# A change to a kernel

A Trainium2 kernel in raw Bass for eight cores. Each change is traced through the code before it is run; then its result is given, and at the end why.

## The inputs

From the reference program:

~~~python
D_MODEL = 1024
BATCH = 8
SEQ = 2048
DEPTH = 1
DEC_BATCH = 128
DEC_SEQ = 1
PAST_LEN = 16384
PAGE_SIZE = 128
PLE_DIM = 256
MIX_WIDTH = D_MODEL
GLA_HEADS = 4
GLA_WIDTH = MIX_WIDTH // 2
GLA_DV = GLA_WIDTH // GLA_HEADS
GLA_DK = GLA_DV // 2
GLA_RANK = 16
GLA_GATE_NORM = 16.0
GLA_CHUNK = 64
CONV_WIDTH = MIX_WIDTH - GLA_WIDTH
CONV_GROUPS = 8
CONV_K = 3
D_FF = ((8 * D_MODEL // 3 + 127) // 128) * 128
EPS = 1e-6
N_NORMS = 8
SPLIT_SIZES = (GLA_HEADS * GLA_DK, GLA_HEADS * GLA_DK, GLA_WIDTH, GLA_WIDTH, GLA_RANK, CONV_WIDTH, CONV_WIDTH, CONV_WIDTH)
IN_COLS = sum(SPLIT_SIZES)
kernel_name = "hymba_gla_shortconv_macaron_decoder_step"
def setup_inputs(seed: int = 0) -> dict:
    key = jax.random.key(seed)
    ks = jax.random.split(key, 24)
    nrm = lambda k, shape, scale: jax.random.normal(k, shape, jnp.float32) * scale
    D = D_MODEL
    return {
        "x_prompt": nrm(ks[0], (BATCH, SEQ, D), 1.0),
        "x_sample": nrm(ks[1], (DEC_BATCH, DEC_SEQ, D), 1.0),
        "state_gla": nrm(ks[2], (DEPTH, DEC_BATCH, GLA_HEADS, GLA_DK, GLA_DV), 1.0),
        "state_conv": nrm(ks[3], (DEPTH, DEC_BATCH, CONV_K - 1, CONV_WIDTH), 1.0),
        "p_prompt": nrm(ks[4], (DEPTH, BATCH, SEQ, PLE_DIM), 1.0),
        "p_sample": nrm(ks[5], (DEPTH, DEC_BATCH, DEC_SEQ, PLE_DIM), 1.0),
        "norm_g": 1.0 + nrm(ks[6], (DEPTH, N_NORMS, D), 0.05),
        "w_in": nrm(ks[7], (DEPTH, D, IN_COLS), D ** -0.5),
        "w_gate_up": nrm(ks[8], (DEPTH, GLA_RANK, GLA_HEADS * GLA_DK), GLA_RANK ** -0.5),
        "b_gate": nrm(ks[9], (DEPTH, GLA_HEADS * GLA_DK), 0.1),
        "gla_norm_g": 1.0 + nrm(ks[10], (DEPTH, GLA_DV), 0.05),
        "conv_w": nrm(ks[11], (DEPTH, CONV_K, CONV_WIDTH), CONV_K ** -0.5),
        "w_out": nrm(ks[12], (DEPTH, MIX_WIDTH, D), MIX_WIDTH ** -0.5),
        "ffn1_gate": nrm(ks[13], (DEPTH, D, D_FF), D ** -0.5),
        "ffn1_up": nrm(ks[14], (DEPTH, D, D_FF), D ** -0.5),
        "ffn1_down": nrm(ks[15], (DEPTH, D_FF, D), D_FF ** -0.5),
        "ffn2_gate": nrm(ks[16], (DEPTH, D, D_FF), D ** -0.5),
        "ffn2_up": nrm(ks[17], (DEPTH, D, D_FF), D ** -0.5),
        "ffn2_down": nrm(ks[18], (DEPTH, D_FF, D), D_FF ** -0.5),
        "w_ple_proj": nrm(ks[19], (DEPTH, PLE_DIM, D), PLE_DIM ** -0.5),
        "w_ple_gate": nrm(ks[20], (DEPTH, D, D), D ** -0.5),
    }
~~~

## The kernel

This version passes the check below. Parts that the changes do not touch are left out, as marked.

~~~python
import contextlib
import numpy as np
import concourse.bass as bass
import concourse.mybir as mybir
from concourse.bass_utils import run_bass_kernel_spmd
F32 = mybir.dt.float32
F32R = mybir.dt.float32r
AF = mybir.ActivationFunctionType
ALU = mybir.AluOpType
NCORES = 8
D = 1024
SEQ = 2048
NS = 16
DFF = 2816
NJ = DFF // 128
PLE = 256
EPS = 1e-6
NTOK = SEQ + NS
TILES = [344] * 6
AHEAD = 6.0
RUN = 20.0
NWS = 20
COMPUTE = ("pe", "act", "dve", "pool")
C_ID, C_MK, C_ONE, C_EPS = 0, 128, 256, 384
C_W = 392
C_OD, C_OV, C_UN, C_LN, C_NI = 0, 128, 256, 384, 512
CR_W = 640
class Ref:
    __slots__ = ("base", "lo", "hi", "ap")
    def __init__(self, base, lo, hi, ap):
        self.base, self.lo, self.hi, self.ap = base, lo, hi, ap
class Buf:
    def __init__(self, name, t, P, W):
        self.name, self.t, self.P, self.W = name, t, P, W
    def v(self, lo, hi, p0=0, p1=None, r=False, a=None, sl=None):
        p1 = self.P if p1 is None else p1
        ap = self.t[p0:p1, lo:hi]
        if r:
            ap = ap.bitcast(F32R)
        if a is not None:
            ap = ap.rearrange("p (a b) -> p a b", a=a)
            if sl is not None:
                ap = ap[:, :, sl[0]:sl[1]]
        return Ref(self.name, lo, hi, ap)
class Prog:
    def __init__(self, nc, stack):
        self.nc, self.stack = nc, stack
        self.streams = {e: [] for e in ("pe", "act", "dve", "pool", "sp")}
        self.seq = {e: 0 for e in COMPUTE}
        self.esem = {e: stack.enter_context(nc.semaphore("s_" + e)) for e in COMPUTE}
        self.dsem, self.dcount = {}, {}
        self.known = {e: {} for e in self.streams}
        self.recs = {}
# ... lines 54 to 56 left out
        self.free = {e: 0.0 for e in self.streams}
        self.link = 0.0
        self.table = None
    def sbuf(self, name, P, W):
        t = self.stack.enter_context(self.nc.sbuf_tensor("sb_" + name, [P, W], F32))
        return Buf(name, t, P, W)
    def psum(self, name):
        t = self.stack.enter_context(self.nc.psum_tensor("ps_" + name, [128, 512], F32))
        self.psum_names.add(name)
        return Buf(name, t, 128, 512)
    def _deps_read(self, r, deps, eng):
        ps = r.base in self.psum_names
        for rec in self.recs.get(r.base, []):
            if ps or (rec[0] < r.hi and r.lo < rec[1]):
                if rec[2] is not None:
                    deps.add(rec[2])
                if ps:
                    for k_, v_ in rec[3].items():
                        if not (k_[0] == "e" and k_[1] == eng):
                            deps.add((k_[0], k_[1], v_))
    def _deps_write(self, w, deps):
        ps = w.base in self.psum_names
        for rec in self.recs.get(w.base, []):
            if ps or (rec[0] < w.hi and w.lo < rec[1]):
                if rec[2] is not None:
                    deps.add(rec[2])
                for k_, v_ in rec[3].items():
                    deps.add((k_[0], k_[1], v_))
    def _reg_read(self, r, tok):
        covered = False
        for rec in self.recs.setdefault(r.base, []):
            if rec[0] < r.hi and r.lo < rec[1]:
                k_ = (tok[0], tok[1])
                rec[3][k_] = max(rec[3].get(k_, 0), tok[2])
                covered = True
        if not covered:
            self.recs[r.base].append([r.lo, r.hi, None, {(tok[0], tok[1]): tok[2]}])
    def _reg_write(self, w, tok):
        lst = self.recs.setdefault(w.base, [])
        lst[:] = [rec for rec in lst if not (w.lo <= rec[0] and rec[1] <= w.hi)]
        lst.append([w.lo, w.hi, tok, {}])
    def ready(self, eng, reads, writes):
        deps = set()
        for r in reads:
            self._deps_read(r, deps, eng)
        for w in writes:
            self._deps_write(w, deps)
        return max([self.done.get(d, 0.0) for d in deps if not (d[0] == "e" and d[1] == eng == "pe")] + [0.0]) + 0.1
    def op(self, eng, fn, reads=(), writes=(), dma=None, ndma=1, is_output=False, dur=None, table=None):
        deps = set()
        for r in reads:
            self._deps_read(r, deps, eng)
        for w in writes:
            self._deps_write(w, deps)
        if dma is None:
            self.seq[eng] += 1
            tok = ("e", eng, self.seq[eng])
        else:
            if dma not in self.dsem:
                self.dsem[dma] = self.stack.enter_context(self.nc.semaphore("d_" + dma))
# ... lines 117 to 144 left out
        for key, val in need.items():
# ... lines 146 to 154 left out
    def finish_waits(self, eng="sp"):
        need = {}
        for d in self.out_tokens:
            key = (d[0], d[1])
            need[key] = max(need.get(key, 0), d[2])
        self.streams[eng].append((sorted(need.items()), None, None, 0))
    def emit(self, block):
        prog = self
        def sem(key):
            return prog.esem[key[1]] if key[0] == "e" else prog.dsem[key[1]]
        def run(engname, e):
            for waits, fn, tok, ndma in prog.streams[engname]:
                for key, val in waits:
                    e.wait_ge(sem(key), val)
                if fn is None:
                    continue
                res = fn(e)
                if tok[0] == "e":
                    ins = res[-1] if isinstance(res, (list, tuple)) else res
                    ins.then_inc(prog.esem[tok[1]], 1)
                else:
                    lst = res if isinstance(res, (list, tuple)) else [res]
                    assert len(lst) == ndma
                    for ins in lst:
                        ins.then_inc(prog.dsem[tok[1]], 16)
        @block.tensor
        def _(e):
            run("pe", e)
        @block.scalar
        def _(e):
            run("act", e)
        @block.vector
        def _(e):
            run("dve", e)
        @block.gpsimd
        def _(e):
            run("pool", e)
        @block.sync
        def _(e):
            run("sp", e)
class Tile:
    def __init__(self, idx, t0, n, ns):
        self.idx, self.t0, self.n, self.ns = idx, t0, n, ns
        self.npr = n - ns
        self.chunks = []
        lo = 0
# ... lines 201 to 204 left out
        o = {}
        o["om"] = 0
        o["E"] = 8 * n
        o["kt"] = 10 * n
# ... lines 209 to 211 left out
        o["sp"] = 18 * n
        o["kz"] = 16 * n + max(512 * len(self.chunks), 2 * n + 256 * len(self.chunks))
        o["p"] = 8 * n
        self.o = o
        self.words = max(NJ * n, o["kz"] + 512)
class Stream:
    def __init__(self, name, h, xn, W, rs, rq, sq, sb):
        self.name, self.h, self.xn, self.W, self.rs, self.rq, self.sq, self.sb = name, h, xn, W, rs, rq, sq, sb
        self.wi = 0
        self.rT = None
        self.tasks = []
        self.pin = None
        self.uc = None
        self.rel = 0
        self.nsq = 0
        self.work = 0.0
        self.end = 0.0
        self.stage = 0
def build_program():
    nc = bass.Bass("TRN2", target_bir_lowering=False)
    def din(name, shape):
        return nc.dram_tensor(name, list(shape), F32, kind="ExternalInput").ap()
    def dout(name, shape):
        return nc.dram_tensor(name, list(shape), F32, kind="ExternalOutput").ap()
# ... lines 236 to 256 left out
    y_d = dout("y", (D, NTOK))
    glap_d = dout("gla_p", (2, 128, 128))
    convp_d = dout("conv_p", (2, 512))
    glas_d = dout("gla_s", (2, 128, NS * 128))
    convs_d = dout("conv_s", (NS, 1024))
    tiles = []
    t0 = 0
    for i, n in enumerate(TILES):
        tiles.append(Tile(i, t0, n, NS if i == len(TILES) - 1 else 0))
        t0 += n
    assert t0 == NTOK
    NMAX = max(TILES)
    WMAX = max(t.words for t in tiles)
    with contextlib.ExitStack() as stack:
        P = Prog(nc, stack)
        cst = P.sbuf("cst", 128, C_W)
        csr = P.sbuf("csr", 128, CR_W)
        ngl = P.sbuf("ngl", 128, 64)
        nglh = P.sbuf("nglh", 128, 64)
        sm = P.sbuf("sm", 128, 16)
        wgu = P.sbuf("wgu", 16, 256)
        bgb = P.sbuf("bgb", 128, 256)
        wrs = P.sbuf("wrs", 128, 128)
        Sst = P.sbuf("Sst", 128, 256)
        Sr = [P.sbuf(f"Sr{i}", 128, 256) for i in range(2)]
        carry = P.sbuf("carry", 128, 8)
        tas = [P.sbuf(f"ta{i}", 128, 512) for i in range(3)]
        tbs = [P.sbuf(f"tb{i}", 128, 512) for i in range(2)]
        ucxs = [P.sbuf(f"ucx{i}", 128, NMAX + 2) for i in range(2)]
        vts = P.sbuf("vts", NS, 512)
        scb = P.sbuf("scb", 128, 4 * 2 * NS)
        cso = P.sbuf("cso", 128, 4 * 2 * NS)
        banks = [P.psum(f"bank{i}") for i in range(8)]
        streams = []
        for i, nm in enumerate("AB"):
            streams.append(Stream(nm, P.sbuf("h" + nm, 128, 8 * NMAX), P.sbuf("xn" + nm, 128, 8 * NMAX),
                                  P.sbuf("W" + nm, 128, WMAX), P.sbuf("rs" + nm, 128, NMAX), P.sbuf("rq" + nm, 128, NMAX),
                                  P.sbuf("sq" + nm, 128, max(4 * NMAX, 1024)), banks[i]))
        for s_ in streams:
            s_.rT = P.sbuf("rT" + s_.name, 128, 4)
            s_.uc = ucxs[streams.index(s_)]
        RW = nc.sbuf_bytes_remaining // 4 - 16
        RW -= RW % 8
        WR = P.sbuf("wring", 128, RW)
        block = stack.enter_context(nc.Block())
        rot = {"bank": 0, "ta": 0, "tb": 0, "am": 0, "oq": 0, "uc": 0}
        def ring(key, items):
            t = items[rot[key] % len(items)]
            rot[key] += 1
            return t
        held = set()
        cur = [streams[0]]
        last = {}
        def nb(hold=False):
            b = min((b_ for b_ in banks[2:] if b_.name not in held), key=lambda b_: (P.ready("pe", [], [b_.v(0, 512)]), last.get(b_.name, 0)))
            rot["bank"] += 1
            last[b.name] = rot["bank"]
            if hold:
                held.add(b.name)
            return b
        def hold():
            while 6 - len(held) < 2:
                yield None
            return nb(True)
        def drop(b):
            held.discard(b.name)
        def ta():
            return ring("ta", tas)
        def tb():
            return ring("tb", tbs)
        def dma_in(eng, name, dst, src):
            P.op(eng, lambda e: e.dma_start(out=dst.ap, in_=src), writes=[dst], dma=name)
        def dma_out(name, dst_ap, src):
            P.op("sp", lambda e: e.dma_start(out=dst_ap, in_=src.ap), reads=[src], dma=name, is_output=True)
        def mms(groups, cover, extra=()):
            def fn(e):
                for out, pairs, first, last in groups:
                    n_ = len(pairs)
                    for i, (a, b) in enumerate(pairs):
                        ins = e.matmul(out.ap, a.ap, b.ap, start=(first and i == 0), stop=(last and i == n_ - 1))
                return ins
            rd = list(extra)
            for g in groups:
                for a, b in g[1]:
                    rd += [a, b]
            us = sum(max(0.06 if a.ap.shape[-1] <= 16 else 0.111, (g[0].hi - g[0].lo) * 0.456e-3) for g in groups for a, b in g[1])
            P.op("pe", fn, reads=rd, writes=[cover], dur=us)
            cur[0].work += us
        def mm(out, pairs, first=True, last=True):
            mms([(out, pairs, first, last)], out)
        def transposes(items, cover):
            def fn(e):
                for out, in_, idn in items:
                    ins = e.transpose(out.ap, in_.ap, idn.ap)
                return ins
            rd = []
            for _, i, d in items:
                rd += [i, d]
            P.op("pe", fn, reads=rd, writes=[cover], dur=0.25 * len(items))
        def act(out, in_, func, bias=None, scale=None):
            kw, rd = {}, [in_]
            for k, v in (("bias", bias), ("scale", scale)):
                if v is not None:
                    kw[k] = v.ap if isinstance(v, Ref) else v
                    if isinstance(v, Ref):
                        rd.append(v)
            table = "silu" if func in (AF.Silu, AF.Tanh) else "ln" if func in (AF.Ln, AF.Exp) else None
            P.op("act", lambda e: e.activation(out=out.ap, in_=in_.ap, func=func, **kw), reads=rd, writes=[out], table=table)
        def tt(out, in0, in1, op, eng="dve"):
            P.op(eng, lambda e: e.tensor_tensor(out=out.ap, in0=in0.ap, in1=in1.ap, op=op), reads=[in0, in1], writes=[out])
        def stt(out, in0, scalar, in1, op0, op1):
            sc = scalar.ap if isinstance(scalar, Ref) else scalar
            rd = [in0, in1] + ([scalar] if isinstance(scalar, Ref) else [])
            P.op("dve", lambda e: e.scalar_tensor_tensor(out=out.ap, in0=in0.ap, scalar=sc, in1=in1.ap, op0=op0, op1=op1),
                 reads=rd, writes=[out])
        def ts(out, in0, s1, s2, op0, op1):
            P.op("dve", lambda e: e.tensor_scalar(out=out.ap, in0=in0.ap, scalar1=s1, scalar2=s2, op0=op0, op1=op1),
                 reads=[in0], writes=[out])
        def cp(out, in_, eng="dve"):
            if eng == "act":
                act(out, in_, AF.Copy)
            else:
                P.op(eng, lambda e: e.tensor_copy(out=out.ap, in_=in_.ap), reads=[in_], writes=[out])
        def memset(ref, val=0.0, eng="dve"):
            P.op(eng, lambda e: e.memset(ref.ap, val), writes=[ref])
        ident = lambda k=128: cst.v(C_ID, C_ID + k, 0, k)
# ... lines 383 to 385 left out
        gvec = lambda g, c, half=False: (nglh if half else ngl).v(g * 8 + c, g * 8 + c + 1)
        def halves(d, blk):
            return [(d, blk, 0, 1024), (d, blk, 1024, 2048)]
        def ffn_w(f):
            o = []
            for j in range(NJ):
                o += [(fA_d[f], j, 1024, 2048), (fA_d[f], j, 0, 1024)]
            return o + [(fB_d[f], mh, 0, 1408) for mh in range(16)]
# ... lines 394 to 406 left out
        def ple_w():
            o = []
            for m2 in range(4):
                o += halves(wpg_d, m2) + [(wpp_d, m2, 0, 512)]
            return o
# ... lines 412 to 417 left out
        def pump(limit=None):
            freed = min(s.rel for s in streams)
            while wst["issued"] < len(order):
                i = wst["issued"]
                if i - freed >= NWS or (limit is not None and i >= limit):
                    return
                d, blk, w0, w1 = order[i]
                words = w1 - w0
                lo = wst["pos"]
                if lo + words > RW:
                    lo = 0
                if any(place[k][0] < lo + words and lo < place[k][1] for k in range(freed, i)):
                    return
                place.append((lo, lo + words))
                wst["pos"] = lo + words
                wst["issued"] += 1
                dst = WR.v(lo, lo + words, r=True)
                src = d[blk * 128:(blk + 1) * 128, w0:w1]
                P.op("pool", (lambda o, s: lambda e: e.dma_start(out=o.ap, in_=s))(dst, src), reads=gate0 if i == 2 else (), writes=[dst],
                     dma=f"ws{i % NWS}")
        def get(S, d, blk, w0=0):
            i = S.wi
            assert order[i][0] is d and order[i][1] == blk and order[i][2] == w0, (i, blk)
            while True:
                pump()
                if i < wst["issued"]:
                    break
                yield None
            S.wi += 1
            base, top = place[i]
            w = lambda lo, hi: WR.v(base + lo, base + hi, r=True)
            w.all = WR.v(base, top)
            return w
        def release(S):
            S.rel = S.wi if S.pin is None else min(S.wi, S.pin)
            pump()
        def later(S, eng, reads, fn):
            S.tasks.append((eng, reads, fn))
        def run_task(S):
            eng, reads, fn = S.tasks.pop(0)
            fn()
        def drain(S):
            while S.tasks:
                run_task(S)
        def xall(S, n):
            return S.xn.v(0, 8 * n)
        def hv(S, c, n):
            return S.h.v(c * n, (c + 1) * n)
        def xv(S, c, n, r=True):
            return S.xn.v(c * n, (c + 1) * n, r=r)
        def wv_(S, T, name, lo, hi, p0=0, p1=128, r=True, **kw):
            return S.W.v(T.o[name] + lo, T.o[name] + hi, p0, p1, r=r, **kw)
        def two(ref, n):
            return Ref(ref.base, ref.lo, ref.hi, ref.ap.rearrange("p (a b) -> p a b", a=2))
        def both(ref, n):
            return Ref(ref.base, ref.lo, ref.hi, ref.ap.unsqueeze(1).to_broadcast([128, 2, n]))
        def pe(reads, writes=(), hot=False):
            return ("pe", reads, writes, hot)
        def other(eng, reads, writes=()):
            return (eng, reads, writes, True)
        def nsq(S, n, pair=False):
            if pair:
                S.nsq += S.nsq % 2
            k = S.nsq % 4
            S.nsq += 2 if pair else 1
            return S.sq.v(k * n, (k + (2 if pair else 1)) * n, r=True)
        def half_of(q, n, k):
            return Ref(q.base, q.lo + k * n, q.lo + (k + 1) * n, q.ap[:, k * n:(k + 1) * n])
        def stat(S, q, n, first, last):
            mm(S.sb.v(0, n), [(csr.v(C_OD, C_OD + 128, r=True), q)], first, last)
        def rsq(S, n, dst, eps):
            t = ta().v(0, n)
            act(t, S.sb.v(0, n), AF.Ln, bias=eps)
            act(dst.v(0, n), t, AF.Exp, scale=-0.5)
        def flush(S, n, pend, seen, total, keep=0):
            while len(pend) > keep:
                q = pend.pop(0)
                stat(S, q, n, seen[0] == 0, seen[0] == total - 1)
                seen[0] += 1
        def boundary(S, T, pend, seen, total, gpre, eps):
            n = T.n
            if pend:
                yield pe(pend, hot=True)
                flush(S, n, pend, seen, total)
            rsq(S, n, S.rq, eps)
            nxt, cnt = [], [0]
            def add_pair(c):
                u = S.xn.v(c * n, (c + 2) * n, r=True)
                un = S.xn.v(c * n, (c + 2) * n)
                hp = S.h.v(c * n, (c + 2) * n)
                yield other("dve", [S.rq.v(0, n), un], [hp])
                tt(two(u, n), two(un, n), both(S.rq.v(0, n), n), ALU.mult)
                tt(hp, hp, un, ALU.add)
            yield from add_pair(0)
            for c in range(0, 8, 2):
                if c < 6:
                    yield from add_pair(c + 2)
                hp = S.h.v(c * n, (c + 2) * n)
                yield other("act", [hp])
                q = nsq(S, n, True)
                act(q, hp, AF.Square)
                for k in range(2):
                    act(xv(S, c + k, n), hv(S, c + k, n), AF.Identity, scale=gvec(gpre, c + k))
                nxt += [half_of(q, n, 0), half_of(q, n, 1)]
                if c >= 2:
                    yield pe(nxt[0:2], hot=True)
                    flush(S, n, nxt, cnt, 8, 2)
            yield pe(nxt, hot=True)
            flush(S, n, nxt, cnt, 8)
            rsq(S, n, S.rs, eps1)
        def evac(S, T, m, bank, g, half, pend):
            n = T.n
            q = nsq(S, n)
            act(q, bank.v(0, n), AF.Square)
            act(xv(S, m, n), bank.v(0, n), AF.Identity, scale=gvec(g, m, half))
            pend.append(q)
        def unit(S, w, n, lo, bank, hold=True):
            yield pe([xall(S, n), w.all], [bank.v(0, n)])
            mm(bank.v(0, n), [(w(lo + k * 128, lo + (k + 1) * 128), xv(S, k, n)) for k in range(8)])
        def enter_stage(S, n, products):
            S.stage += 1
            S.end = S.work + products * n * 0.456e-3
        def ffn(S, T, f, gpost, gnext):
            n = T.n
            hid = lambda j: S.W.v(j * n, (j + 1) * n, r=True)
            enter_stage(S, n, 16 * NJ + 176)
            for j in range(NJ):
                w = yield from get(S, fA_d[f], j, 1024)
                bu_ = yield from hold()
                yield from unit(S, w, n, 0, bu_)
                release(S)
                w = yield from get(S, fA_d[f], j, 0)
                bg_ = yield from hold()
                yield from unit(S, w, n, 0, bg_)
                release(S)
                def gated(j=j, bu_=bu_, bg_=bg_):
                    t = ta().v(0, n)
                    tt(t, bg_.v(0, n), S.rs.v(0, n), ALU.mult)
                    act(t, t, AF.Silu)
                    tt(hid(j), bu_.v(0, n), t, ALU.mult)
                    drop(bu_)
                    drop(bg_)
                later(S, "dve", [bg_.v(0, n), S.rs.v(0, n)], gated)
            pend, seen = [], [0]
            drain(S)
            for m in range(8):
                bk = yield from hold()
                for half in range(2):
                    if half:
                        drain(S)
                    w = yield from get(S, fB_d[f], 2 * m + half)
                    yield pe([S.W.v(half * 11 * n, (half + 1) * 11 * n), w.all] + (pend if half else []), [bk.v(0, n)])
# ... lines 570 to 574 left out
                def out(m=m, bk=bk):
                    evac(S, T, m, bk, gpost, True, pend)
                    drop(bk)
                    if m == 4:
                        t = ta().v(0, n)
                        act(t, S.rs.v(0, n), AF.Ln)
                        q = nsq(S, n)
                        act(q, t, AF.Exp, scale=-2.0, bias=lneps)
                        pend.append(q)
# ... lines 584 to 608 left out
        def conv_chunk(S, T, c):
            for k in range(3):
                yield from conv_unit(S, T, c, k)
# ... lines 612 to 633 left out
        def gla_norm(bo, w, osq_ref, eng="act"):
            bq = nb()
            mm(bq.v(0, w), [(csr.v(C_OV, C_OV + 128, r=True), osq_ref)])
            tl = ta().v(0, w)
            act(tl, bq.v(0, w), AF.Ln, bias=eps1)
            rsh = tb().v(0, w)
            act(rsh, tl, AF.Exp, scale=-0.5)
            t2 = ta()
            stt(t2.v(0, w), bo.v(0, w), sm.v(0, 1), rsh, ALU.mult, ALU.mult)
            return t2
        def mixer(S, T):
# ... lines 645 to 647 left out
            enter_stage(S, n, 256)
            secs = [(lo, hi, False) for lo, hi in T.chunks] + ([(npr, n, True)] if ns else [])
            for hh in range(2):
                q0 = 64 * (1 - hh)
# ... lines 652 to 655 left out
            mm(bk.v(0, n, 0, 16), [(wrs.v(c * 16, (c + 1) * 16, r=True), xv(S, c, n)) for c in range(8)])
            yield other("dve", [bk.v(0, n), S.rs.v(0, n)])
            tt(W.v(o["kz"], o["kz"] + n, 0, 16, r=True), bk.v(0, n, 0, 16), S.rs.v(0, n, 0, 16), ALU.mult)
            drop(bk)
            tt(S.rq.v(0, n), S.rs.v(0, n), S.rs.v(0, n), ALU.mult)
            for i in range(4):
                w = yield from get(S, wg_d, i // 2, (i % 2) * 1024)
                bk = yield from hold()
                yield from unit(S, w, n, 0, bk)
                release(S)
                def out(i=i, bk=bk):
                    t = ta().v(0, n)
                    tt(t, bk.v(0, n), S.rs.v(0, n), ALU.mult)
                    act(wv_(S, T, "om", i * n, (i + 1) * n), t, AF.Silu)
                    drop(bk)
                later(S, "dve", [bk.v(0, n), S.rs.v(0, n)], out)
            drain(S)
            bt = yield from hold()
            yield pe([S.rs.v(0, n), W.v(o["kz"], o["kz"] + n)], [bt.v(0, 512)])
            transposes([(bt.v(k * 128, (k + 1) * 128, 0, hi - lo), S.rs.v(lo, hi), ident()) for k, (lo, hi, smp) in enumerate(secs)],
                       bt.v(0, 512))
            for k, (lo, hi, smp) in enumerate(secs):
                cp(S.rT.v(k, k + 1, 0, hi - lo), bt.v(k * 128, k * 128 + 1, 0, hi - lo))
            drop(bt)
            sps = []
            for k, (lo, hi, smp) in enumerate(secs):
                c = hi - lo
                bk = nb()
                mm(bk.v(0, 256, 0, c), [(W.v(o["kz"] + lo, o["kz"] + hi, 0, 16, r=True), wgu.v(0, 256, r=True))])
                t = ta()
                tt(t.v(0, 256, 0, c), bk.v(0, 256, 0, c), bgb.v(0, 256, 0, c), ALU.add)
                act(t.v(0, 256, 0, c), t.v(0, 256, 0, c), AF.Exp, scale=-1.0)
# ... lines 688 to 737 left out
            def vrow(k, lo_, hi_, c):
                if secs[k][2]:
                    return vts.v(lo_, hi_, 0, c, r=True)
                return wv_(S, T, "vt", k * 512 + lo_, k * 512 + hi_, 0, c)
# ... lines 742 to 754 left out
            def kz_build(lo, hi):
                c = hi - lo
                bt = nb()
                transposes([(bt.v(pp * 128, (pp + 1) * 128, 0, c), wv_(S, T, "kt", pp * n + lo, pp * n + hi, r=False), ident()) for pp in range(2)],
                           bt.v(0, 256))
                dst = W.t[0:c, o["kz"]:o["kz"] + 512].bitcast(F32R).rearrange("p (a q d) -> p a q d", a=2, q=4)[:, :, 0:4:3, :]
                src = bt.t[0:c, 0:256].rearrange("p (a q d) -> p a q d", a=2, q=2)
                P.op("act", lambda e: e.activation(out=dst, in_=src, func=AF.Copy), reads=[bt.v(0, 256)],
                     writes=[W.v(o["kz"], o["kz"] + 512)])
# ... lines 764 to 838 left out
            def piece():
                for v in sg:
                    if v == "unit":
                        return True
                    yield v
                return False
# ... lines 845 to 890 left out
                def out(m=m, bk=bk):
                    evac(S, T, m, bk, 3, False, pend)
                    drop(bk)
# ... lines 894 to 896 left out
        def sample_gla(S, T, sgs, kz_build):
# ... lines 898 to 903 left out
            G = 2
            ng = NS // G
            def spread(g):
                for b in range(G):
                    lo = (g % 2) * 1024 + b * 512
                    act(S.xn.v(lo, lo + 512, 0, NS, r=True), vts.v(0, 512, 0, NS), AF.Copy, scale=cst.v(C_ID + g * G + b, C_ID + g * G + b + 1, 0, NS))
            def decay(g, pp):
                lo = (g % 4) * 256
                sg = sgs[pp * 2 + g // 4](lo, lo + 256)
                sn = Ref(sg.base, sg.lo, sg.hi, WR.t[:, sg.lo:sg.hi])
                ab = W.t[:, o["E"] + pp * n + npr + g * G:o["E"] + pp * n + npr + g * G + G].unsqueeze(2).to_broadcast([128, G, 128])
                P.op("dve", lambda e: e.tensor_tensor(out=sg.ap.rearrange("p (a b) -> p a b", a=G), in0=sn.ap.rearrange("p (a b) -> p a b", a=G), in1=ab, op=ALU.mult),
                     reads=[sn, W.v(o["E"], o["E"] + 2 * n)], writes=[sg])
                return sg, sn
            spread(0)
            for g in range(ng):
# ... lines 920 to 923 left out
                for pp in range(2):
# ... lines 925 to 934 left out
                    mm(bk.v(0, 256), prs)
                    yield other("dve", [bk.v(0, 256)])
                    tt(sg, sn, bk.v(0, 256), ALU.add)
                    drop(bk)
                    new.append((sg, sn))
                yield "unit"
                for pp in range(2):
                    sg, sn = new[pp]
                    yield pe([sn])
                    groups = []
                    for b in range(G):
                        bb = g * G + b
                        q2 = Ref(W.name, o["qtz"], o["qtz"] + 4 * n,
                                 W.t[:, o["qtz"]:o["qtz"] + 4 * n].bitcast(F32R).rearrange("p (a b) -> p a b", a=4)[:, 2 * pp:2 * pp + 2, npr + bb])
                        col = (pp * NS + bb) * 2
                        groups.append((bo.v(col, col + 2), [(WR.v(sg.lo + b * 128, sg.lo + (b + 1) * 128, r=True), q2)], True, True))
                    mms(groups, bo.v(0, 64))
                    dma_out("o_glas%d%d" % (pp, g % 2), glas_d[pp, :, g * 256:(g + 1) * 256], sn)
            S.pin = None
            oq = S.xn.v(0, 64, r=True)
            yield other("act", [bo.v(0, 64)], [oq])
            act(oq, bo.v(0, 64), AF.Square)
            yield "unit"
            yield pe([oq])
            t2 = gla_norm(bo, 64, oq)
            for hd in range(4):
                pp, hh = hd // 2, hd % 2
                src = t2.t[:, 0:64].rearrange("p (a b c) -> p a b c", a=2, b=NS)[:, pp, :, hh]
                P.op("dve", (lambda a_, b_, c_: lambda e: e.tensor_tensor(out=a_, in0=b_, in1=c_, op=ALU.mult))(
                    W.t[:, hd * n + npr:(hd + 1) * n].bitcast(F32R), W.t[:, hd * n + npr:(hd + 1) * n], src),
                    reads=[W.v(hd * n + npr, (hd + 1) * n), t2.v(0, 64)], writes=[W.v(hd * n + npr, (hd + 1) * n)])
        def load_p(S, T):
            for k2 in range(2):
                dma_in("pool", "pin%d%s" % (k2, S.name), wv_(S, T, "p", k2 * T.n, (k2 + 1) * T.n), p_d[k2 * 128:(k2 + 1) * 128, T.t0:T.t0 + T.n])
        stage_x = tbs + ucxs
        def x_src(T, c):
            return x_d[c * 128:(c + 1) * 128, T.t0:T.t0 + T.n]
        def load_h(S, T, c):
            dma_in("sp", "hin%d%s" % (c, S.name), hv(S, c, T.n), x_src(T, c))
        def load_s(T, c):
            t = stage_x[c % 4]
            dma_in("sp", "xs_" + t.name, t.v(0, T.n), x_src(T, c))
        def enter_chunk(S, T, c, nxt):
            n = T.n
            xr = stage_x[c % 4].v(0, n)
            act(xv(S, c, n), xr, AF.Identity, scale=gvec(0, c))
            q = nsq(S, n)
            act(q, xr, AF.Square)
            nxt.append(q)
            if c + 4 < 8:
                load_s(T, c + 4)
# ... lines 986 to 1001 left out
        def turn(S, T, pend, seen, N):
            n = T.n
            nxt, cnt = [], [0]
            yield pe(pend, hot=True)
            flush(S, n, pend, seen, 8)
            rsq(S, n, S.rq, eps4)
            if N is not None and owner[0] is not S:
                while owner[0] is not None:
                    yield None
                owner[0] = S
                for c in range(4):
                    load_s(N, c)
            for c in range(8):
                if N is not None:
                    yield other("act", [stage_x[c % 4].v(0, n)], [xv(S, c, n)])
                    enter_chunk(S, N, c, nxt)
                    if c >= 1:
                        yield pe([nxt[0]], hot=True)
                        flush(S, n, nxt, cnt, 8, 1)
                omr = lambda r: S.W.v(c * n, (c + 1) * n, r=r)
                yield other("dve", [S.rq.v(0, n), omr(False)])
                stt(omr(True), omr(False), gvec(7, c), S.rq.v(0, n), ALU.mult, ALU.mult)
                tt(hv(S, c, n), hv(S, c, n), omr(False), ALU.add)
                dma_out("oy%d%s" % (c, S.name), y_d[c * 128:(c + 1) * 128, T.t0:T.t0 + n], hv(S, c, n))
            if N is not None:
                owner[0] = None
                yield pe(nxt, hot=True)
                flush(S, n, nxt, cnt, 8)
                rsq(S, n, S.rs, eps1)
                for c in range(8):
                    load_h(S, N, c)
        def ple(S, T, N):
            n = T.n
            enter_stage(S, n, 80)
            pend, seen = [], [0]
            for m in range(8):
                if N is not None and owner[0] is None:
                    owner[0] = S
                    for c in range(4):
                        load_s(N, c)
                if m % 2 == 0:
                    ws = []
                    for q in range(2):
                        w = yield from get(S, wpg_d, m // 2, q * 1024)
                        ws.append(w)
                    wp_ = yield from get(S, wpp_d, m // 2)
                q = m % 2
                bg_ = yield from hold()
                bp_ = yield from hold()
                yield from unit(S, ws[q], n, 0, bg_)
                flush(S, n, pend, seen, 8, 2)
                yield pe([wp_.all, wv_(S, T, "p", 0, 2 * n)], [bp_.v(0, n)])
                mm(bp_.v(0, n), [(wp_((q * 2 + k) * 128, (q * 2 + k + 1) * 128), wv_(S, T, "p", k * n, (k + 1) * n)) for k in range(2)])
                if q == 1:
                    release(S)
                def out(m=m, bg_=bg_, bp_=bp_):
                    t = ta().v(0, n)
                    tt(t, bg_.v(0, n), S.rs.v(0, n), ALU.mult)
                    act(t, t, AF.Tanh, scale=0.5)
                    omr = lambda r: S.W.v(m * n, (m + 1) * n, r=r)
                    stt(omr(True), t, 1.0, bp_.v(0, n), ALU.add, ALU.mult)
                    drop(bg_)
                    drop(bp_)
                    sqr = nsq(S, n)
                    act(sqr, omr(False), AF.Square)
                    pend.append(sqr)
                later(S, "dve", [bg_.v(0, n), bp_.v(0, n), S.rs.v(0, n)], out)
            drain(S)
            yield from turn(S, T, pend, seen, N)
        def stream_prog(S, mine):
            yield from enter(S, mine[0])
            for k, T in enumerate(mine):
                yield from ffn(S, T, 0, 1, 2)
                yield from mixer(S, T)
                yield from ffn(S, T, 1, 5, 6)
                load_p(S, T)
                yield from ple(S, T, mine[k + 1] if k + 1 < len(mine) else None)
        dma_in("sp", "c_ngl", ngl.v(0, 64), ngl_d[:, :])
        for c in range(8):
            load_h(streams[0], tiles[0], c)
        dma_in("sp", "c_cst", cst.v(0, C_W), cst_d[:, :])
        dma_in("pool", "c_csr", csr.v(0, CR_W, r=True), csr_d[:, :])
# ... lines 1084 to 1092 left out
        asks = [None, None]
        alive = [True, True]
        def step(k):
            cur[0] = streams[k]
            try:
                asks[k] = next(progs[k])
            except StopIteration:
                alive[k] = False
                asks[k] = None
                streams[k].rel = len(order)
                pump()
        steps = 0
        while any(alive):
            for k in range(2):
                if alive[k] and asks[k] is None:
                    step(k)
            now = P.free["pe"]
            best = None
            for k in range(2):
                S = streams[k]
                if S.tasks:
                    eng, rd, fn = S.tasks[0]
                    r = max(P.ready(eng, rd, []), P.free[eng] - 0.3)
                    rank = (0, 0, r) if r <= now + 0.2 else (1, r, k)
                    if best is None or rank < best[0]:
                        best = (rank, k + 2)
                if not alive[k] or asks[k] is None or len(S.tasks) > 2:
                    continue
                eng, rd, wr, hot = asks[k]
                r = P.ready(eng, rd, wr)
                if eng != "pe":
                    r = max(r, P.free[eng] - 0.3)
                if r <= now + (0.2 if eng != "pe" else 0.0):
                    lead = streams[0].work - streams[1].work
                    if streams[0].stage != streams[1].stage:
                        want = k == 1
                    else:
                        want = (k == 0) == (lead < AHEAD or streams[0].end - streams[0].work < RUN)
                    rank = (0, 0 if eng != "pe" else 1 if hot else 2 if want else 3, r)
                else:
                    rank = (1, r, k)
                if best is None or rank < best[0]:
                    best = (rank, k)
            if best is None:
                steps += 1
                assert steps < 100000, "both streams wait"
                continue
            if best[1] > 1:
                run_task(streams[best[1] - 2])
                continue
            step(best[1])
            if steps == 0 and streams[0].wi == 1:
                steps = 1
                dma_in("sp", "c_sm", sm.v(0, 16), sm_d[:, :])
                dma_in("sp", "c_bg", bgb.v(0, 256), bg_d[:, :])
                dma_in("sp", "c_sc", scb.v(0, 4 * 2 * NS), sc_d[:, :])
                dma_in("pool", "c_wgu", wgu.v(0, 256, r=True), wgu_d[:, :])
                dma_in("pool", "c_wr", wrs.v(0, 128, r=True), wr_d[:, :])
        assert all(s.wi == len(order) for s in streams)
        P.finish_waits("sp")
        P.emit(block)
    return nc
def _chunks_km(w, cols):
    K = w.shape[0] // 128
    return np.ascontiguousarray(w[:, cols].reshape(K, 128, len(cols)).transpose(1, 0, 2))
def _prep_shared(inp):
    f32 = np.float32
# ... lines 1160 to 1196 left out
    def pair(w, c0a, c0b):
        return np.concatenate([_chunks_km(w, ar(c0a, c0a + 128)), _chunks_km(w, ar(c0b, c0b + 128))], axis=1).reshape(128, 2048)
    CB, CC, CH = 1552, 2064, 2576
# ... lines 1200 to 1210 left out
_NC_CACHE = {}
def kernel(**inputs):
# ... lines 1213 to 1227 left out
    R = res.results
# ... lines 1229 to 1237 left out
~~~

## The check

Each version is built for the chip and then run in the instruction-level simulator with its race detector on. The run must end, and the outputs must be finite and agree with the reference within bounds. A version can fail by a data race, a semaphore race, a deadlock, NaN or inf, wrong values, a read of memory that it has not written, or a refusal by the build. The simulator fills memory that was never written with NaN and refuses most reads of bytes that still belong to an earlier tile. The race detector takes semaphore waits and drains, with what follows from them, as order. Queue order serves between TensorE's matmuls and transposes, except in the row-tile case below; on another engine it does not order a compute instruction's write after an earlier compute instruction's read, whatever the distance. It also counts as data races, when nothing orders them, two engines on one PSUM bank and 32-partition quadrant, reads included; two matmuls from different row tiles of one tiling mode into one bank and quadrant; and two Pool instructions in which different Q7 cores both read or both write the same 16 partitions, the cores being counted from each operand's start partition. A wait on an engine's compute instruction covers its earlier compute instructions. Most reads of SBUF or PSUM bytes last written under another tensor's name are refused, padding included.

## Change 1, to the kernel above

~~~diff
--- before.py
+++ after.py
@@ -19,6 +19,8 @@
 TILES = [344] * 6
 AHEAD = 6.0
 RUN = 20.0
+URGE = 2.0
+DEEP = 2.5
 NWS = 20
 COMPUTE = ("pe", "act", "dve", "pool")
 C_ID, C_MK, C_ONE, C_EPS = 0, 128, 256, 384
@@ -82,19 +84,29 @@
                     deps.add(rec[2])
                 for k_, v_ in rec[3].items():
                     deps.add((k_[0], k_[1], v_))
+    def _split(self, base, lo, hi):
+        out = []
+        for rec in self.recs.setdefault(base, []):
+            cuts = [rec[0]] + [x for x in (lo, hi) if rec[0] < x < rec[1]] + [rec[1]]
+            for p, q in zip(cuts[:-1], cuts[1:]):
+                out.append([p, q, rec[2], dict(rec[3])])
+        self.recs[base] = out
+        return out
     def _reg_read(self, r, tok):
-        covered = False
-        for rec in self.recs.setdefault(r.base, []):
+        k_ = (tok[0], tok[1])
+        at = r.lo
+        for rec in sorted(self._split(r.base, r.lo, r.hi), key=lambda x: x[0]):
             if rec[0] < r.hi and r.lo < rec[1]:
-                k_ = (tok[0], tok[1])
                 rec[3][k_] = max(rec[3].get(k_, 0), tok[2])
-                covered = True
-        if not covered:
-            self.recs[r.base].append([r.lo, r.hi, None, {(tok[0], tok[1]): tok[2]}])
+                if rec[0] > at:
+                    self.recs[r.base].append([at, rec[0], None, {k_: tok[2]}])
+                at = max(at, rec[1])
+        if at < r.hi:
+            self.recs[r.base].append([at, r.hi, None, {k_: tok[2]}])
     def _reg_write(self, w, tok):
-        lst = self.recs.setdefault(w.base, [])
-        lst[:] = [rec for rec in lst if not (w.lo <= rec[0] and rec[1] <= w.hi)]
+        lst = [rec for rec in self._split(w.base, w.lo, w.hi) if not (w.lo <= rec[0] and rec[1] <= w.hi)]
         lst.append([w.lo, w.hi, tok, {}])
+        self.recs[w.base] = lst
     def ready(self, eng, reads, writes):
         deps = set()
         for r in reads:
@@ -220,6 +232,9 @@
         self.wi = 0
         self.rT = None
         self.tasks = []
+        self.lazy = []
+        self.tg = None
+        self.ntg = 0
         self.pin = None
         self.uc = None
         self.rel = 0
@@ -280,7 +295,7 @@
         Sst = P.sbuf("Sst", 128, 256)
         Sr = [P.sbuf(f"Sr{i}", 128, 256) for i in range(2)]
         carry = P.sbuf("carry", 128, 8)
-        tas = [P.sbuf(f"ta{i}", 128, 512) for i in range(3)]
+        tas = [P.sbuf(f"ta{i}", 128, 512) for i in range(2)]
         tbs = [P.sbuf(f"tb{i}", 128, 512) for i in range(2)]
         ucxs = [P.sbuf(f"ucx{i}", 128, NMAX + 2) for i in range(2)]
         vts = P.sbuf("vts", NS, 512)
@@ -294,6 +309,7 @@
                                   P.sbuf("sq" + nm, 128, max(4 * NMAX, 1024)), banks[i]))
         for s_ in streams:
             s_.rT = P.sbuf("rT" + s_.name, 128, 4)
+            s_.tg = [P.sbuf("tg%d" % i + s_.name, 128, NMAX) for i in range(2)]
             s_.uc = ucxs[streams.index(s_)]
         RW = nc.sbuf_bytes_remaining // 4 - 16
         RW -= RW % 8
@@ -451,10 +467,13 @@
         def release(S):
             S.rel = S.wi if S.pin is None else min(S.wi, S.pin)
             pump()
-        def later(S, eng, reads, fn):
-            S.tasks.append((eng, reads, fn))
+        def later(S, eng, reads, fn, urge=0.0):
+            S.tasks.append((eng, reads, fn, urge))
         def run_task(S):
-            eng, reads, fn = S.tasks.pop(0)
+            eng, reads, fn, urge = S.tasks.pop(0)
+            fn()
+        def run_lazy(S):
+            eng, reads, fn, urge = S.lazy.pop(0)
             fn()
         def drain(S):
             while S.tasks:
@@ -473,8 +492,11 @@
             return Ref(ref.base, ref.lo, ref.hi, ref.ap.unsqueeze(1).to_broadcast([128, 2, n]))
         def pe(reads, writes=(), hot=False):
             return ("pe", reads, writes, hot)
-        def other(eng, reads, writes=()):
-            return (eng, reads, writes, True)
+        def other(eng, reads, writes=(), urge=0.0):
+            return (eng, reads, writes, urge)
+        def tgate(S, n):
+            S.ntg += 1
+            return S.tg[S.ntg % 2].v(0, n)
         def nsq(S, n, pair=False):
             if pair:
                 S.nsq += S.nsq % 2
@@ -501,19 +523,21 @@
                 flush(S, n, pend, seen, total)
             rsq(S, n, S.rq, eps)
             nxt, cnt = [], [0]
+            added = [False] * 8
             def add_pair(c):
                 u = S.xn.v(c * n, (c + 2) * n, r=True)
                 un = S.xn.v(c * n, (c + 2) * n)
                 hp = S.h.v(c * n, (c + 2) * n)
-                yield other("dve", [S.rq.v(0, n), un], [hp])
                 tt(two(u, n), two(un, n), both(S.rq.v(0, n), n), ALU.mult)
                 tt(hp, hp, un, ALU.add)
-            yield from add_pair(0)
+                added[c] = True
             for c in range(0, 8, 2):
-                if c < 6:
-                    yield from add_pair(c + 2)
+                later(S, "dve", [S.rq.v(0, n), S.xn.v(c * n, (c + 2) * n)], (lambda c_: lambda: add_pair(c_))(c), URGE)
+            for c in range(0, 8, 2):
+                while not added[c]:
+                    yield None
                 hp = S.h.v(c * n, (c + 2) * n)
-                yield other("act", [hp])
+                yield other("act", [hp], (), URGE)
                 q = nsq(S, n, True)
                 act(q, hp, AF.Square)
                 for k in range(2):
@@ -550,14 +574,18 @@
                 bg_ = yield from hold()
                 yield from unit(S, w, n, 0, bg_)
                 release(S)
-                def gated(j=j, bu_=bu_, bg_=bg_):
-                    t = ta().v(0, n)
+                t = tgate(S, n)
+                def gate(bg_=bg_, t=t):
                     tt(t, bg_.v(0, n), S.rs.v(0, n), ALU.mult)
                     act(t, t, AF.Silu)
+                    drop(bg_)
+                def gated(j=j, bu_=bu_, t=t):
+                    while S.lazy:
+                        run_lazy(S)
                     tt(hid(j), bu_.v(0, n), t, ALU.mult)
                     drop(bu_)
-                    drop(bg_)
-                later(S, "dve", [bg_.v(0, n), S.rs.v(0, n)], gated)
+                later(S, "dve", [bg_.v(0, n), S.rs.v(0, n)], gate)
+                later(S, "dve", [bu_.v(0, n), t], gated)
             pend, seen = [], [0]
             drain(S)
             for m in range(8):
@@ -664,7 +692,7 @@
                 yield from unit(S, w, n, 0, bk)
                 release(S)
                 def out(i=i, bk=bk):
-                    t = ta().v(0, n)
+                    t = tgate(S, n)
                     tt(t, bk.v(0, n), S.rs.v(0, n), ALU.mult)
                     act(wv_(S, T, "om", i * n, (i + 1) * n), t, AF.Silu)
                     drop(bk)
@@ -1018,18 +1046,22 @@
                     if c >= 1:
                         yield pe([nxt[0]], hot=True)
                         flush(S, n, nxt, cnt, 8, 1)
-                omr = lambda r: S.W.v(c * n, (c + 1) * n, r=r)
-                yield other("dve", [S.rq.v(0, n), omr(False)])
-                stt(omr(True), omr(False), gvec(7, c), S.rq.v(0, n), ALU.mult, ALU.mult)
-                tt(hv(S, c, n), hv(S, c, n), omr(False), ALU.add)
-                dma_out("oy%d%s" % (c, S.name), y_d[c * 128:(c + 1) * 128, T.t0:T.t0 + n], hv(S, c, n))
+                def leave(c=c):
+                    om = S.W.v(c * n, (c + 1) * n)
+                    stt(S.W.v(c * n, (c + 1) * n, r=True), om, gvec(7, c), S.rq.v(0, n), ALU.mult, ALU.mult)
+                    tt(hv(S, c, n), hv(S, c, n), om, ALU.add)
+                    dma_out("oy%d%s" % (c, S.name), y_d[c * 128:(c + 1) * 128, T.t0:T.t0 + n], hv(S, c, n))
+                    if N is not None:
+                        load_h(S, N, c)
+                S.lazy.append(("dve", [S.rq.v(0, n), S.W.v(c * n, (c + 1) * n)], leave, -URGE))
             if N is not None:
                 owner[0] = None
                 yield pe(nxt, hot=True)
                 flush(S, n, nxt, cnt, 8)
                 rsq(S, n, S.rs, eps1)
-                for c in range(8):
-                    load_h(S, N, c)
+            else:
+                while S.lazy:
+                    yield None
         def ple(S, T, N):
             n = T.n
             enter_stage(S, n, 80)
@@ -1054,18 +1086,20 @@
                 mm(bp_.v(0, n), [(wp_((q * 2 + k) * 128, (q * 2 + k + 1) * 128), wv_(S, T, "p", k * n, (k + 1) * n)) for k in range(2)])
                 if q == 1:
                     release(S)
-                def out(m=m, bg_=bg_, bp_=bp_):
-                    t = ta().v(0, n)
+                t = tgate(S, n)
+                def gate(bg_=bg_, t=t):
                     tt(t, bg_.v(0, n), S.rs.v(0, n), ALU.mult)
                     act(t, t, AF.Tanh, scale=0.5)
+                    drop(bg_)
+                def out(m=m, bp_=bp_, t=t):
                     omr = lambda r: S.W.v(m * n, (m + 1) * n, r=r)
                     stt(omr(True), t, 1.0, bp_.v(0, n), ALU.add, ALU.mult)
-                    drop(bg_)
                     drop(bp_)
                     sqr = nsq(S, n)
                     act(sqr, omr(False), AF.Square)
                     pend.append(sqr)
-                later(S, "dve", [bg_.v(0, n), bp_.v(0, n), S.rs.v(0, n)], out)
+                later(S, "dve", [bg_.v(0, n), S.rs.v(0, n)], gate)
+                later(S, "dve", [bp_.v(0, n), t], out)
             drain(S)
             yield from turn(S, T, pend, seen, N)
         def stream_prog(S, mine):
@@ -1110,25 +1144,26 @@
             best = None
             for k in range(2):
                 S = streams[k]
-                if S.tasks:
-                    eng, rd, fn = S.tasks[0]
-                    r = max(P.ready(eng, rd, []), P.free[eng] - 0.3)
-                    rank = (0, 0, r) if r <= now + 0.2 else (1, r, k)
-                    if best is None or rank < best[0]:
-                        best = (rank, k + 2)
-                if not alive[k] or asks[k] is None or len(S.tasks) > 2:
+                for queue, code in ((S.tasks, 2), (S.lazy, 4)):
+                    if queue:
+                        eng, rd, fn, urge = queue[0]
+                        r = max(P.ready(eng, rd, []), P.free[eng] - (DEEP if urge > 0 else 0.3))
+                        rank = (0, 0, r - urge) if r <= now + 0.2 else (1, r - urge, k)
+                        if best is None or rank < best[0]:
+                            best = (rank, k + code)
+                if not alive[k] or asks[k] is None or len(S.tasks) > 4:
                     continue
                 eng, rd, wr, hot = asks[k]
                 r = P.ready(eng, rd, wr)
                 if eng != "pe":
-                    r = max(r, P.free[eng] - 0.3)
+                    r = max(r, P.free[eng] - (DEEP if hot > 0 else 0.3))
                 if r <= now + (0.2 if eng != "pe" else 0.0):
                     lead = streams[0].work - streams[1].work
                     if streams[0].stage != streams[1].stage:
                         want = k == 1
                     else:
                         want = (k == 0) == (lead < AHEAD or streams[0].end - streams[0].work < RUN)
-                    rank = (0, 0 if eng != "pe" else 1 if hot else 2 if want else 3, r)
+                    rank = (0, 0, r - hot) if eng != "pe" else (0, 1 if hot else 2 if want else 3, r)
                 else:
                     rank = (1, r, k)
                 if best is None or rank < best[0]:
@@ -1138,7 +1173,7 @@
                 assert steps < 100000, "both streams wait"
                 continue
             if best[1] > 1:
-                run_task(streams[best[1] - 2])
+                (run_task if best[1] < 4 else run_lazy)(streams[best[1] % 2])
                 continue
             step(best[1])
             if steps == 0 and streams[0].wi == 1:
~~~

### Trace

1. Hunks in order.
- Constants `URGE`, `DEEP`: scheduler ranks.
- `_split`, `_reg_read`, `_reg_write`: the records from which the semaphore waits of `op` are derived.
- `Stream`: `lazy`, `tg`, `ntg`.
- `tas`: 3 buffers to 2.
- `tg0/1A/B`: four SBUF buffers [128, 344] fp32; `RW` changes.
- `later`, `run_task`, `run_lazy`, `other`, `tgate`: 4-tuples, a lazy queue, a 2-slot ring per stream.
- `boundary`: `add_pair` becomes four tasks on `xn`, `h`, `rq`.
- `ffn`: `gated` splits into `gate` and `gated`; banks `bg_`, `bu_`, `hid(j)` in `W`.
- `mixer` `out`: `tgate` replaces `ta`.
- `turn`: `leave(c)` is deferred with `load_h`; `W`, `h`, `rq`, semaphores `oy*`, `hin*`.
- `ple`: `out` splits into `gate` and `out`.
- Main loop: lazy queue, task limit 4, dispatch.

2. Records. Does the split lose a dependency? A record [0,688) meeting a write [0,344) becomes [0,344) and [344,688), each with the writer and a copy of the readers. The first is dropped after `op` has taken its deps, and the new token waited on them. `_reg_read` fills gaps with `[at, rec[0], None, ...]`, so partly covered reads are now fully registered. PSUM still matches any record of the bank through `ps or`. Waits therefore follow emission order, and faults can come from emitting in a wrong order.

3. Space. Per partition: minus 512 words, plus 4×344 = 1376 words, net 864 words = 3456 bytes. `RW = nc.sbuf_bytes_remaining // 4 - 16` is computed afterwards and absorbs it. The absolute `RW` is not formed here.

4. `tas` ring of 2. In `gla_norm`, `tl` takes one slot and `t2` the other; `t2` is returned. In `sample_gla` the four DVE reads of `t2` follow with no yield. `rsq`, `m == 4` and the `secs` loop write and read their slot with no yield between. The caller in `step_d` is left out, so longer holds there cannot be checked.

5. `tgate` in `ffn`. Is slot t(j) overwritten before `gated(j)` reads it? j=0 takes tg[1], j=1 tg[0], j=2 tg[1], j=21 tg[0]. The slot is chosen early but written only in `gate`. `S.tasks.pop(0)` is FIFO: gate0, gated0, gate1, gated1, gate2. So gated0 is emitted before gate2, whose write waits on the recorded DVE read. `gate` writes t under its own name before any read. Operands match the engines: one PSUM input per DVE instruction. `ple` repeats the pattern for m=0..7. The mixer's `out` writes and reads t inside one task.

6. Banks. `bg_` drops after its DVE read is emitted, `bu_` after `gated`. `hold` admits a new hold while at most 4 are held. Tasks need no hold and are ranked every pass, so held banks always come free. Bank reuse waits through `_deps_write`.

7. `boundary`. Tasks for c=0,2,4,6 are queued. `while not added[c]: yield None` holds the Square and the `xv` writes of pair c until its add is emitted. Pairs are disjoint in `xn` and `h`. c=6 is awaited last, so all four read `rq` before `boundary` ends. The next writer of `rq` comes later. With `asks[k]` None the queue loop still runs, which gives progress.

8. Lazy `leave(c)`. It reads `S.rq` and W[c·344,(c+1)·344), rewrites both that range and h chunk c, stores, then reloads h. Who writes these before the queue empties?
- `W`: the first write after `turn` is `hid(0)` in `gated`, preceded by `while S.lazy: run_lazy(S)`. All eight leaves are emitted first, with `cur[0]` affecting only cost figures.
- `rq`: the next `rsq(S, n, S.rq, eps)` is in `boundary` after the ffn, beyond gated0.
- `h`: next touched in `add_pair`, equally late. `load_h` writes h after `dma_out` read it and waits on the `oy` token at 16 per DMA.
- `xn`, `sq`, `sb`, `rs`: `leave` touches none of them.
- `pin` loads into `W`: `load_p` comes two stages later.
Each `oy{c}` DMA follows a DVE write that waited on `hin{c}`, which waited on the previous `oy{c}`. One DMA is in flight per semaphore.

9. Last tile. Six tiles over two streams; with `N` None the stream spins on `while S.lazy: yield None` and stays alive until empty. `any(alive)` cannot end early, and `finish_waits` sees every output token.

10. Order on SP. `load_h` now sits directly behind its `dma_out`, so SP waits for the store's completion before issuing more. Every wait names a token emitted earlier, so the engine queues form no cycle. This only costs time.

11. Dispatch codes. Tasks give k+2 = 2,3; lazy gives 4,5; `best[1] % 2` recovers k. `later` always appends four fields. `other` now returns `urge` (0.0 by default, `URGE` in `boundary`) where `hot` stood, read only as `hot > 0` and `r - hot` for non-PE asks. A direct `S.tasks.append` in left-out code would break unpacking; none is printed.

12. Task limit `> 4`. In `ffn` and `ple` each unit adds two tasks, so depth in units stays near the old one. In `ple`, `flush(..., 2)` runs each m. The `sq` ring has 4 slots. Can five squares be pending? At m, flush leaves at most 2. Before the next flush, pending `out` tasks may run. A step is refused above 4 tasks, and each unpaired unit holds `bp_`. At flush of m, `bg_`, `bp_` of m are held, and the second hold needed at most 4 held, so up to three earlier `bp_` could be held only if their gates had run. FIFO allows one such: gate(m-2) done, out(m-2), gate(m-1), out(m-1) pending holds 1+2+2 = 5 banks. Then pend reaches 2+2 = 4, which fits. An older pending out(m-3) would need 1+2+2+2 = 7 banks, above 6. At m=7, `drain` adds out(5), out(6), out(7) on top of 2 kept: is 5 possible?

13. That case needs out(5) pending at flush of m=7, with 5 of 6 banks held by this stream and pend holding squares 3,4. Then square 7 takes the slot of square 3 (k = nsq % 4) before `turn` flushes it, giving a wrong statistic. It needs the step past `yield pe` of unit 7 to outrank out(5). out(5) waits on the Tanh of gate5, while units 6 and its projection (about 1.6 µs of modelled PE time) lie between. A ready DVE task ranks (0,0,·), above PE asks at (0,1..3,·). It stays unready only if ACT or DVE is backlogged, and the other stream must hold at most one bank. The same arises for m=3..7 in the middle only up to 4, so m=7 is the sole exposure. The down loop of `ffn` drains once per m, before its second half, which bounds its pend.

14. Weighing. No fault is certain on the printed lines. The riskiest new access is `hid(0)` overwriting W[0,344) under pending `leave` tasks, closed by `while S.lazy: run_lazy(S)`. Possible but schedule-dependent faults are the `sq` overrun at m=7 in `ple` and a `ta` hold in left-out mixer code with the ring at 2; both would give wrong values, not a race. The forecast is a pass.

Verdict before the run: it passes the check (chance of passing: 66 in 100).

### Result

The version failed with a semaphore race.

~~~text
SemaphoreRace: SP (I-18330) increments semaphore 172:d_o_glas00 from 32 to 48 and is not ordered after Pool (I-17858)'s wait for it >= 32, which can be met by SP (I-18314) (incremented it to 16), SP (I-18322) (incremented it to 32) and also by SP (I-18322) (incremented it to 32) and this update: on hardware the wait may pass after either.
~~~

## Trying a fix

The trace did not check this semaphore. `dma_out("o_glas%d%d" % (pp, g % 2), ...)` puts g=0, 2, 4, 6 of pp=0 on d_o_glas00, at counts 16, 32, 48, 64. By `lo = (g % 4) * 256` and `sgs[pp * 2 + g // 4]`, the first two read piece `sgs[0]` and the last two read `sgs[1]`. Pool's wait for 32 (I-17858) therefore fits a ring load over `sgs[0]` only. SP's third store (I-18330, 32 to 48) is ordered neither after that wait nor after the two counted increments, because SP issues it without waiting for either. `_split` likely set it off: an older record straddling both pieces used to stay whole and collect 64; now each part keeps its own count. The new `RW` also moves pieces. A repair must keep later stores out of a partial wait. One semaphore per store does so without making SP wait.

~~~diff
--- before.py
+++ after.py
@@ -978,5 +978,5 @@
                         groups.append((bo.v(col, col + 2), [(WR.v(sg.lo + b * 128, sg.lo + (b + 1) * 128, r=True), q2)], True, True))
                     mms(groups, bo.v(0, 64))
-                    dma_out("o_glas%d%d" % (pp, g % 2), glas_d[pp, :, g * 256:(g + 1) * 256], sn)
+                    dma_out("o_glas%d%d" % (pp, g), glas_d[pp, :, g * 256:(g + 1) * 256], sn)
             S.pin = None
             oq = S.xn.v(0, 64, r=True)
~~~

With g from 0 to 7 and pp 0 or 1, each of the 16 names carries one store, so every wait is for 16 and no further increment follows. `finish_waits` collects each output token by its own key. The cost is 12 more semaphores against the 256 on the core, of which some are reserved; the printed names leave room, though left-out lines may add some. The main risk is a hidden fault: the `sq` overrun at m=7, or a long `ta` hold. Chance of passing: 77 in 100.

The patched version passed the check.

The pass bears out that giving each of the 16 stores its own semaphore cures the fault, in the check; the patched version was not run on a chip. No overlap is given up, only 12 more semaphores. Ordering each store after the previous one's completion would also do. That `_split`, or `RW`, set it off stays a guess at left-out lines; no run tested either alone.

## Why change 1 failed

For a wait for at least a count of DMA increments, an increment left out of it is safe only when it is ordered after the wait, or after the increments that the wait counted. The Trainium skill, "DMA: Bandwidth & Descriptors", gives the ground: engines post their increments independently, so with DMAs sharing a semaphore a partial total can pass before the earlier DMA is done. A chip could overwrite `sn` while it is still being stored. The shared name stood in the passing kernel too; there the wait was likely for the full total, or no such wait arose.

The trace in hindsight. Step 2 asked only "Does the split lose a dependency?" and concluded that faults "can come from emitting in a wrong order". It assumed that narrower records are harmless. They can lower a waited value, and a value below the running total of a shared DMA semaphore is ambiguous unless each DMA that it leaves out is ordered after the wait or after the increments that the wait counted.

Step 8 checked "One DMA is in flight per semaphore" for `oy{c}` alone. Step 4 looked at `sample_gla` only for `t2`, and no step looked at its stores, although the `g % 2` in their name and `ng = NS // G` are printed. Step 3 said `RW` "absorbs it" and missed that ring placement in `pump` moves. The exact overlap needs unprinted lines, but the hazard was visible.

The counts in step 3 hold. Step 12 stopped at 2+2 = 4 pending squares, and step 13 called m=7 "the sole exposure". Both left out `out(m)`, which is queued after the flush of m and may also run before the flush of m+1. By the same bank count, 2+3 = 5 squares are therefore possible for m=4..6 too. The patched version keeps the four-slot `sq` ring and two-buffer `tas`, and neither suspected fault of step 14 showed in its check.

To carry over. When a change refines dependency records or shifts a ring's placement, list every DMA semaphore name that several DMAs share. Check that no wait can name an intermediate count while a later DMA on that semaphore is ordered neither after that wait nor after the increments it counts.
